# A change to a kernel

A Trainium2 kernel in raw Bass. Each change is traced through the code before it is run; then its result is given, and at the end why.

## The inputs

From the reference program:

~~~python
D_MODEL = 1024
BATCH = 1
SEQ = 512
DEPTH = 1
DEC_BATCH = 1
DEC_SEQ = 64
PAST_LEN = 512
CHUNK = 64
SSM_WIDTH = D_MODEL
SSM_GROUP = 16
SSM_GROUPS = SSM_WIDTH // SSM_GROUP
SSM_STATE = 64
N_HEADS = 16
HEAD_DIM = 64
N_KV_HEADS = 4
Q_PER_KV = N_HEADS // N_KV_HEADS
ATT_WIDTH = N_HEADS * HEAD_DIM
KV_WIDTH = N_KV_HEADS * HEAD_DIM
WINDOW = 128
WIN_CHUNKS = WINDOW // CHUNK
N_MEM = 256
X_HEADS = 4
X_HEAD_DIM = D_MODEL // X_HEADS
X_WIDTH = X_HEADS * X_HEAD_DIM
D_FF = 4 * D_MODEL
EPS = 1e-6
NEG_INF = -1e30
OFF_Q = SSM_WIDTH
OFF_K = OFF_Q + ATT_WIDTH
OFF_V = OFF_K + KV_WIDTH
OFF_GS = OFF_V + KV_WIDTH
OFF_GA = OFF_GS + D_MODEL
IN_WIDTH = OFF_GA + D_MODEL
kernel_name = "hybrid_s5_swa_streaming_step"
~~~

The reference program's inputs, by name, type and shape:

~~~text
x_prompt: float32 [1, 512, 1024]
x_sample: float32 [1, 64, 1024]
mem_prompt: float32 [1, 256, 1024]
cache_win_k: float32 [1, 1, 128, 4, 64]
cache_win_v: float32 [1, 1, 128, 4, 64]
state_ssm_re: float32 [1, 1, 64, 64]
state_ssm_im: float32 [1, 1, 64, 64]
cache_mem_k: float32 [1, 1, 256, 4, 256]
cache_mem_v: float32 [1, 1, 256, 4, 256]
norm_mix_pre: float32 [1, 1024]
norm_mix_post: float32 [1, 1024]
w_in: float32 [1, 1024, 4608]
ssm_a_re: float32 [1, 64, 64]
ssm_a_im: float32 [1, 64, 64]
ssm_log_dt: float32 [1, 64]
ssm_b_re: float32 [1, 64, 64, 16]
ssm_b_im: float32 [1, 64, 64, 16]
ssm_c_re: float32 [1, 64, 16, 64]
ssm_c_im: float32 [1, 64, 16, 64]
ssm_d: float32 [1, 1024]
w_glu: float32 [1, 1024, 1024]
attn_sinks: float32 [1, 16]
p_ssm: float32 [1, 1024, 1024]
p_att: float32 [1, 1024, 1024]
w_out: float32 [1, 1024, 1024]
norm_x_pre: float32 [1, 1024]
norm_x_post: float32 [1, 1024]
norm_mem: float32 [1, 1024]
w_xq: float32 [1, 1024, 1024]
w_xk: float32 [1, 1024, 1024]
w_xv: float32 [1, 1024, 1024]
w_xo: float32 [1, 1024, 1024]
norm_ff_pre: float32 [1, 1024]
norm_ff_post: float32 [1, 1024]
w_ff1: float32 [1, 1024, 4096]
w_ff2: float32 [1, 4096, 1024]
~~~

## The kernel

This version passes the check below. Parts that the changes do not touch are left out, as marked.

~~~python
import math
from contextlib import ExitStack
import concourse.bass as bass
from concourse import mybir
F32 = mybir.dt.float32
F32R = mybir.dt.float32r
I32 = mybir.dt.int32
ACT = mybir.ActivationFunctionType
ALU = mybir.AluOpType
AX = mybir.AxisListType
P = 128
D = 1024
KT = D // P
TP, TS = 512, 64
TT = TP + TS
# ... lines 16 to 20 left out
KV = NKV * HD
PAIRS = 32
SB = 4
NB = TT // SB
NBP = TP // SB
PB = 4
MAGIC = 1.5 * 2.0 ** 23
TWO_PI = 2 * math.pi
C1 = 6.28125
C2 = 0.0019350051879882812
C3 = TWO_PI - C1 - C2
T_Z, T_PATT, T_GLU, T_PSSM, T_WOUT = 0, 36, 44, 52, 60
T_XK, T_XV, T_XQ, T_XO, T_FF = 68, 76, 84, 92, 100
# ... lines 34 to 41 stand in the diff
class Chain:
    def __init__(self, eng, sem):
        self.eng, self.sem, self.base, self.k, self.i, self.per = eng, sem, 0, 0, None, 0
# ... lines 45 to 48 left out
    def enter(self, i, first, per):
        self.base += self.k - first * per
        self.k, self.i, self.per, self.first = 0, i, per, first
    def leave(self, end):
        assert self.k == self.per, (self.k, self.per)
        self.base += end * self.per
        self.k, self.i = 0, None
def build(nc, a):
    ds = bass.ds
    ctx = ExitStack()
    with ctx:
# ... lines 60 to 70 left out
        ident = at(0, "ident", [P, P])
        ones = at(512, "ones", [P, P])
        gains = at(1024, "gains", [P, 64])
        eps = at(1280, "eps", [P, 1])
        halfpi = at(1312, "halfpi", [P, 1])
        sink = at(1344, "sink", [P, 8])
        cidx = at(1376, "cidx", [P, NB])
        cmask = at(1952, "cmask", [P, NB])
        fin = at(2528, "fin", [P, 2, PAIRS, 2])
        init = at(3040, "init", [P, 2, PAIRS])
# ... lines 81 to 96 left out
        sq = at(N0, "sq", [P, 2, TT])
        raw = at(N0 + 2 * TT * 4, "raw", [P, 2, TT])
# ... lines 99 to 110 left out
        def nxt(name, shape, dt=F32):
            n = 4
            for s in shape[1:]:
                n *= s
            r = at(off[0], name, shape, dt)
            off[0] += (n + 31) // 32 * 32
            return r
# ... lines 118 to 139 stand in the diff
        npwi = at(N0 + 4 * TT * 4 + 1024, "npwi", [P, 5, PAIRS])
        thl = at(N0 + 4 * TT * 4 + 1664, "thl", [P, 3, PAIRS])
        earg = raw
# ... lines 143 to 146 left out
        vp = nxt("vp", [P, 9, KV])
        bias = nxt("bias", [P, 8, 192])
# ... lines 149 to 156 left out
        kout = nxt("kout", [P, 2, KV])
        fout = nxt("fout", [PAIRS, 4, P])
# ... lines 159 to 162 left out
        bH = at(S0, "bH", [P, KT, TT], F32R)
        bL = at(S0 + KT * TT * 4, "bL", [P, KT, TT], F32R)
# ... lines 165 to 183 left out
        gp = ctx.enter_context(nc.psum_tensor("gp", [P, 4, 512], F32))
        sp_ = ctx.enter_context(nc.psum_tensor("sp", [P, 4, 512], F32))
        x_copy = nc.dram_tensor("x_scratch", (P, KT * TT), F32).ap()
# ... lines 187 to 192 stand in the diff
        x_spilled = sem("x_spilled")
        x_back = sem("x_back")
        v_read = sem("v_read")
# ... lines 196 to 208 left out
        state_stored = sem("state_stored")
# ... lines 210 to 213 left out
        evac_act = sem("evac_act")
        evac_dve = sem("evac_dve")
        in_h = sem("in_h")
        in_l = sem("in_l")
        raw_ready = sem("raw_ready")
# ... lines 219 to 247 left out
        tab_ps = sem("tab_ps")
        xtab_cp = sem("xtab_cp")
        toep_cp = sem("toep_cp")
# ... lines 251 to 257 stand in the diff
        y_evac = sem("y_evac")
        gelu_done = sem("gelu_done")
        fin_ps = sem("fin_ps")
        fin_cp = sem("fin_cp")
        va_ps = sem("va_ps")
        va_cp = sem("va_cp")
# ... lines 264 to 320 left out
        def _(sp):
# ... lines 322 to 325 left out
            for i, (t0, n) in enumerate(tok):
                src = a["x_prompt"][0, t0:t0 + n, :] if i < 4 else a["x_sample"][0]
# ... lines 328 to 333 left out
            for i, name in enumerate(("ssm_a_re", "ssm_a_im", None, "state_ssm_re", "state_ssm_im")):
                if name:
                    src = a[name][0] if len(a[name].shape) == 3 else a[name][0, 0]
# ... lines 337 to 353 left out
            for t0, name in ((T_PATT, "p_att"), (T_GLU, "w_glu"), (T_PSSM, "p_ssm"), (T_WOUT, "w_out"), (T_XK, "w_xk"),
                             (T_XV, "w_xv"), (T_XQ, "w_xq"), (T_XO, "w_xo")):
                for j in range(8):
                    load_w(t0 + j, j % 2, w_of[name][:, :, j * P:(j + 1) * P])
                    if t0 == T_PATT and j >= 3:
                        load_gate = j - 3
                        if load_gate == 0:
# ... lines 361 to 363 left out
                            sp.wait_ge(y_ps, 8)
# ... lines 365 to 390 left out
            for h in range(2):
# ... lines 392 to 394 left out
                sp.dma_start(a["y_sample"][0][:, c], yst[0:TS, 4, c]).then_inc(stored, 16)
            sp.wait_ge(stored, 16 * 6)
            sp.wait_ge(state_stored, 16 * 8)
            sp.wait_ge(mem_stored, 16 * 2)
        @block.gpsimd
        def _(pool):
# ... lines 401 to 405 left out
            seq(g.tensor_scalar(cmask[:], cidx[:], 1.0, 0.0, ALU.min, ALU.add))
            seq(g.memset(ident[:], 0.0))
            g.affine_select(out=ident[:], in_=ident[:], compare_op=ALU.not_equal, fill=1.0, base=0,
# ... lines 409 to 415 stand in the diff
            def phase_args(m):
                sh = [P, PB, NB]
                th = bk(thl[:, 0, ds(PB * m, PB)], sh)
                tl = bk(thl[:, 1, ds(PB * m, PB)], sh)
                ci = cidx[:].unsqueeze(1).broadcast_to(sh)
                e0 = earg[:, 0].rearrange("p (j c) -> p j c", j=PB)
                e1 = earg[:, 1].rearrange("p (j c) -> p j c", j=PB)
# ... lines 423 to 427 left out
                g.tensor_tensor(e0, e0, e1, ALU.add).then_inc(earg_ready, 1)
            def in_table(m):
                pool.wait_ge(tab_ps, m)
                sh = [P, PB, SB, 16]
                for c, (f0, f1, op) in enumerate(((0, 1, ALU.subtract), (1, 0, ALU.add))):
                    for i, (f, b) in enumerate(((f0, 0), (f1, 1))):
                        fa = fb[:, f, :, ds(PB * m, PB)].rearrange("p s j -> p j s").unsqueeze(3).broadcast_to(sh)
                        ba = btab[:, b, :, ds(PB * m, PB)].rearrange("p k j -> p j k").unsqueeze(2).broadcast_to(sh)
                        last = g.tensor_tensor(prod[:, i, :, 0:SB, :], fa, ba, ALU.mult)
# ... lines 437 to 448 stand in the diff
                    for i, (f, b) in enumerate((f0, f1)):
                        fa = f[:, :, ds(PB * m, PB)].rearrange("p s j -> p j s").unsqueeze(3).broadcast_to(sh)
                        ca = ctab[:, b, ds(PB * m, PB), :].unsqueeze(2).broadcast_to(sh)
                        last = g.tensor_tensor(prod[:, i], fa, ca, ALU.mult)
# ... lines 453 to 458 left out
                last.then_inc(tab_ready, 1)
                pool.wait_ge(tab_ready, m + 1)
# ... lines 461 to 476 stand in the diff
            pool.wait_ge(in_h, KT)
            phase_args(0)
            for m in range(PAIRS // PB):
# ... lines 480 to 487 stand in the diff
                    phase_args(m + 1)
            pool.wait_ge(gemm_done, T_PATT)
            for j in range(2):
                r = slice(64 * j, 64 * j + 64)
# ... lines 492 to 494 left out
            for half in range(2):
                there = slice(64 - 64 * half, 128 - 64 * half)
                g.tensor_copy(kx[64 * half:64 * half + 64], z[there, 16:18, :]).then_inc(kx_ready, 1)
                pool.wait_ge(kx_ready, half + 1)
            pool.wait_ge(va_cp, 6)
            for half in range(2):
                there = slice(64 - 64 * half, 128 - 64 * half)
                g.tensor_copy(ksx[64 * half:64 * half + 64], ks[there]).then_inc(kx_ready, 1)
                pool.wait_ge(kx_ready, half + 3)
            def sum_squares(n):
                for k in range(1, KT):
                    pool.wait_ge(sq_ready, SQUARES[n] + k + 1)
                    g.tensor_tensor(acc[:], acc[:], sq[:, k % 2], ALU.add).then_inc(sq_used, 1)
# ... lines 508 to 511 left out
            for k in range(KT):
                pool.wait_ge(x_part, k + 1)
                g.tensor_tensor(x[:, k, :], x[:, k, :], raw[:, k % 2, :], ALU.add).then_inc(x_done, 1)
# ... lines 515 to 518 left out
        def _(act):
            seq = Chain(act, act_seq)
            s_ = nc.scalar
            def split_h(t, j):
                w, s = j % 2, j % 4
                act.wait_ge(w_loaded[w], 8 * (t - w) + 16)
                if not isinstance(t, int) or t >= 4:
                    act.wait_ge(gemm_done, t - 3)
                s_.activation(wH[s][:], wraw[w][:], ACT.Copy).then_inc(wh_done, 1)
            def result(j):
                return gp[:, 2 * (j % 2):2 * (j % 2) + 2, 0:HT]
# ... lines 530 to 540 left out
            def row_h(i):
                t0, n = tok[i]
# ... lines 543 to 546 left out
                last.then_inc(xh_done, 1) if i < 4 else last.then_inc(in_h, KT)
# ... lines 548 to 550 left out
            s_.activation(gains[:], sp_[:, 3, 0:64], ACT.Copy).then_inc(g_cp, 1)
# ... lines 552 to 559 left out
            def square(n, src, k):
                if k == 0:
                    if n > 1:
                        act.wait_ge(sum_ps, n - 1)
                    s_.activation(acc[:], src, ACT.Square).then_inc(sq_ready, 1)
                else:
                    if k > 2:
                        act.wait_ge(sq_used, ADDS[n] + k - 2)
                    s_.activation(sq[:, k % 2], src, ACT.Square).then_inc(sq_ready, 1)
            def square_for_pe(src, k):
                if k >= 2:
                    act.wait_ge(x4_used, k - 1)
                s_.activation(sq[:, k % 2], src, ACT.Square).then_inc(sq_ready, 1)
# ... lines 573 to 576 left out
            def keep_rstd(n, i):
                act.wait_ge(rstd_ps, n)
                s_.activation(halves(rs[:]), sp_[:, 0:2, 0:HT], ACT.Copy).then_inc(rs_ready, 1)
            def cut_x(gain, k):
                s_.activation(aH[:, k, :], x[:, k, :], ACT.Copy, scale=gains[:, 8 * gain + k:8 * gain + k + 1]).then_inc(in_h, 1)
            n_raw = [0]
            def cut_h(dst, src):
                n_raw[0] += 1
                act.wait_ge(raw_ready, n_raw[0])
                s_.activation(dst, src, ACT.Copy).then_inc(in_h, 1)
            def evac_z(t, j):
                act.wait_ge(gemm_done, t + 1)
                if 8 <= t < 16:
                    q = q4[:, (t - 8) // 2, :, (t % 2) * CH:(t % 2 + 1) * CH]
# ... lines 591 to 596 stand in the diff
                split_h(t + AHEAD, t + AHEAD)
                if t == 0:
                    act.wait_ge(st_ps, 1)
                    s_.activation(dz[:, 0:5, :], sp_[:, 3, 0:160].rearrange("p (i r) -> p i r", i=5), ACT.Copy).then_inc(st_cp, 1)
                if t == 1:
                    act.wait_ge(st_ps, 2)
                    for c in range(2):
                        for q in range(2):
                            src = sp_[0:64, 2 * c + q, :].rearrange("p (r g k) -> p g r k", g=2, k=16)
# ... lines 606 to 610 left out
                if t == 2:
                    act.wait_ge(st_ps, 3)
                    s_.activation(btab[:].rearrange("p c k r -> p c (k r)"), sp_[:, 0:2, :], ACT.Copy).then_inc(st_cp, 1)
# ... lines 614 to 617 left out
                    s_.activation(dz[:, 12], dz[:, 9], ACT.Sin, scale=-0.5, bias=halfpi[:, 0:1]).then_inc(disc_a, 1)
                evac_z(t, t)
                for i in {3: (0, 1), 4: (2, 3), 5: (4,)}.get(t, ()):
                    t0, n = tok[i]
                    for kh in range(2):
                        act.wait_ge(xt_ps, 2 * i + kh + 1)
                        src = sp_[:, (2 * i + kh) % 4, :].rearrange("p (k c) -> p k c", k=4)[:, :, 0:n]
# ... lines 625 to 646 stand in the diff
                    act.wait_ge(gate_stored[j % 2], 8 * (n - j % 2))
# ... lines 648 to 668 stand in the diff
            with nc.allow_non_contiguous_dma(reason="16 sinks, once"):
                for j in range(2):
                    for par in range(2):
                        src = a["attn_sinks"][0].rearrange("(r j p) -> j p r", j=2, p=2)[j, par]
                        act.dma_start(sink[64 * j:64 * j + 64, 4 * par:4 * par + 4],
                                      src.partition_broadcast(64)).then_inc(sink_loaded, 16)
            for i in range(5):
                act.wait_ge(va_ps, i + 1)
                n = 2 if i < 4 else 1
                rows_ = P if i < 4 else TS
                s_.activation(vp[0:rows_, 2 * i:2 * i + n, :],
                              gp[0:rows_, i % 4, 0:n * KV].rearrange("p (i c) -> p i c", i=n), ACT.Copy).then_inc(va_cp, 1)
            act.wait_ge(va_ps, 6)
            s_.activation(kout[:, 0, :], gp[:, 1, 0:KV], ACT.Copy)
            s_.activation(kout[0:TS, 1, :], gp[0:TS, 1, KV:2 * KV], ACT.Copy)
# ... lines 684 to 690 stand in the diff
            act.dma_start(a["win_k_sample"][0, 0, 64:128].rearrange(flat), kout[0:TS, 1, :]).then_inc(state_stored, 16)
            act.dma_start(a["win_v_prompt"][0, 0].rearrange(flat), vp[:, 6, :]).then_inc(state_stored, 16)
            act.dma_start(a["win_v_sample"][0, 0, 64:128].rearrange(flat), vp[0:TS, 8, :]).then_inc(state_stored, 16)
            for i, name in enumerate(("ssm_re_prompt", "ssm_im_prompt", "ssm_re_sample", "ssm_im_sample")):
                act.dma_start(a[name][0, 0].rearrange("(r g) p -> r (g p)", g=2), fout[:, i, :]).then_inc(state_stored, 16)
            def soften(n, b, c0):
                act.wait_ge(m_ready, n + 1)
                for i in range(8):
                    last = s_.activation(sc[b][:, i, c0:192], sc[b][:, i, c0:192], ACT.Exp, bias=negm[:, b, i:i + 1],
                                         accum_out=den[:, b, i:i + 1])
# ... lines 701 to 707 left out
            def band_step(n, b, wide=True, before=True, c0=0):
                for h in range(2):
                    if wide:
                        act.wait_ge(pt_ps, 2 * n + h + 1)
                        s_.activation(pta[b][:, 4 * h:4 * h + 4, :],
                                      sp_[:, 0, :].rearrange("p (i c) -> p i c", i=4), ACT.Copy).then_inc(pta_cp, 1)
                    if h == 0 and before:
                        turned(n - 1)
                if c0 is not None:
                    soften(n + 1, 1 - b, c0)
            soften(0, 0, 128)
            band_step(0, 0, wide=False, before=False, c0=64)
            band_step(1, 1)
            with act.Fori(1, 3) as i:
                for b in range(2):
                    band_step(2 * i + b, b)
# ... lines 724 to 728 left out
            act.wait_ge(state_stored, 16 * 8)
            for k in range(KT):
                s_.activation(aH[:, k, :].rearrange("p (n q) -> p n q", q=CH), att_slab(k), ACT.Copy).then_inc(in_h, 1)
# ... lines 732 to 736 left out
            for j in range(8):
                split_h(T_PATT + j + AHEAD, j + AHEAD)
                if j == 0:
                    gate_sig(0)
                    act.wait_ge(y_evac, 9)
# ... lines 742 to 748 stand in the diff
                split_h(T_GLU + j + AHEAD, j + AHEAD)
                act.wait_ge(gemm_done, T_GLU + j + 1)
                s_.activation(halves(raw[:, j % 2]), result(j), ACT.Sigmoid).then_inc(evac_act, 1)
                cut_h(aH[:, j, :], sq[:, j % 2])
# ... lines 753 to 772 left out
            for j in range(8):
# ... lines 774 to 776 left out
                s_.activation(halves(o[:, j, :]), result(j), ACT.Copy).then_inc(evac_act, 1)
                act.wait_ge(evac_act, ACT_BEFORE[T_WOUT] + j + 1)
# ... lines 779 to 784 left out
            def evac_mem(t, j):
# ... lines 786 to 788 left out
                dst = mkT[:, j, :] if t < T_XV else mvT[:, j % 2, :]
                s_.activation(dst, gp[:, 2 * (j % 2), 0:NMEM], ACT.Copy).then_inc(evac_act, 1)
# ... lines 791 to 802 left out
            for i in range(4):
                act.wait_ge(smk_ps, i + 1)
                s_.activation(smkT[:, 2 * i:2 * i + 2, :],
                              sp_[:, 2 + i % 2, :].rearrange("p (k c) -> p k c", k=2), ACT.Copy).then_inc(smk_cp, 1)
# ... lines 807 to 821 left out
            def cross_out(i):
                t0, n = tok[i]
# ... lines 824 to 878 left out
        def _(dve):
            seq = Chain(dve, dve_seq)
            v = nc.vector
            def split_l(t, j):
                w, s = j % 2, j % 4
                dve.wait_ge(wh_done, t + 1)
                v.tensor_tensor(wL[s][:], wraw[w][:], wH[s][:], ALU.subtract).then_inc(wl_done, 1)
            def result(j):
                return gp[:, 2 * (j % 2):2 * (j % 2) + 2, 0:HT]
# ... lines 888 to 890 left out
            def cut_l(dst, src, h):
                n_in[0] += 1
                dve.wait_ge(in_h, n_in[0])
                v.tensor_tensor(dst, src, h, ALU.subtract).then_inc(in_l, 1)
# ... lines 895 to 904 left out
            def row_l(i):
                t0, n = tok[i]
# ... lines 907 to 967 left out
            for t in range(8):
# ... lines 969 to 1010 left out
                if t == 4:
# ... lines 1012 to 1032 left out
                    tt(d(21), pw[:, 0, 4, :], init[:, 1], ALU.mult)
                    tt(d(22), pw[:, 1, 4, :], init[:, 0], ALU.mult)
                    v.tensor_tensor(a4init[:, 1], d(21), d(22), ALU.add).then_inc(coef_ready, 1)
                    dve.wait_ge(st_ps, 3)
# ... lines 1037 to 1061 stand in the diff
                for i, c in ((0, 0), (2, 1)):
# ... lines 1063 to 1122 stand in the diff
                for j in range(2):
                    head = 4 * (i % 4) + 2 * j + i // 4
                    r = slice(64 * j, 64 * j + 64)
                    last = v.tensor_scalar(bias[r, i, :], dist[r, :], -2.0 ** (-8.0 * (head + 1) / 16), None, ALU.mult)
# ... lines 1127 to 1173 left out
            band_step(8, 0, ahead=False)
            dve.wait_ge(state_stored, 16 * 8)
            for k in range(KT):
# ... lines 1177 to 1183 stand in the diff
            for j in range(8):
# ... lines 1185 to 1191 stand in the diff
                dve.wait_ge(gsig_ready, 8 + j + 1)
                dve.wait_ge(gemm_done, T_PSSM + j + 1)
                v.tensor_tensor(halves(sq[:, j % 2]), result(j), halves(gsig[:, j % 2]), ALU.mult).then_inc(evac_dve, 1)
                dve.wait_ge(evac_dve, 8 + j + 1)
                dve.wait_ge(in_l, n_in[0])
                v.tensor_tensor(raw[:, j % 2], sq[:, j % 2], m1[:, j, :], ALU.add).then_inc(raw_ready, 1)
# ... lines 1198 to 1216 left out
            def kv_out(i):
                dve.wait_ge(kvt_ps, i + 1)
                dst = mk if i < 8 else mv
# ... lines 1220 to 1235 left out
            for j in range(8):
# ... lines 1237 to 1239 left out
                v.tensor_tensor(halves(xq[:, j, :]), result(j), halves(rs[:]), ALU.mult).then_inc(evac_dve, 1)
            def cross_max(i):
# ... lines 1242 to 1247 left out
                ps = gp[0:n, 2 * (i % 2):2 * (i % 2) + 2, :].rearrange("p b (h c) -> p b h c", h=2)
# ... lines 1249 to 1260 left out
            for i in range(5):
# ... lines 1262 to 1265 left out
                t0, n = tok[i]
# ... lines 1267 to 1305 left out
        def _(pe):
            mm = nc.tensor.matmul
            tr = nc.tensor.transpose
# ... lines 1309 to 1352 left out
            def z_slab(t, j, ready=None):
                free = None if isinstance(t, int) and t < 2 else (evac_act, t - 1)
                gemm(t, j, aH, aL, free, ready, ((0, 256), (256, 320)) if isinstance(t, int) and 8 <= t < 16 else ((0, HT), (HT, HT)))
            for t in range(8):
# ... lines 1357 to 1377 left out
                for i in {3: (0, 1), 4: (2, 3), 5: (4,)}.get(t, ()):
# ... lines 1379 to 1381 left out
                    for kh in range(2):
                        if i >= 2:
                            pe.wait_ge(xt_cp, 2 * i + kh - 3)
                        for k in range(4):
# ... lines 1386 to 1433 stand in the diff
                    pe.wait_ge(s_read, n)
                for kv in range(4):
                    for par in range(2):
                        r = slice(64 * par, 64 * par + 64)
# ... lines 1438 to 1441 left out
            def k_keys(n, c0):
                c = slice(CH * n - 2 * CH + c0, CH * n + CH)
# ... lines 1444 to 1462 stand in the diff
                    pe.wait_ge(va_cp, i // 2 - 3)
                n = P if i < 8 else TS
                for h in range(2):
                    last = tr(gp[0:n, (i // 2) % 4, (i % 2) * KV + h * P:(i % 2) * KV + (h + 1) * P],
                              z[:, 18 + h, CH * i:CH * i + n], ident[:])
                if i % 2 or i == 8:
                    last.then_inc(va_ps, 1)
            pe.wait_ge(cache_loaded, 32)
            pe.wait_ge(va_cp, 3)
            for h in range(2):
                tr(gp[:, 1, h * P:(h + 1) * P], z[:, 16 + h, TP - P:TP], ident[:])
                tr(gp[0:TS, 1, KV + h * P:KV + (h + 1) * P], z[:, 16 + h, TP:TT], ident[:])
                last = tr(gp[:, 2, h * P:(h + 1) * P], ck[:, h * P:(h + 1) * P], ident[:])
# ... lines 1476 to 1485 stand in the diff
                if not isinstance(n, int) or n >= 1:
                    pe.wait_ge(att_done, n)
                else:
                    pe.wait_ge(va_cp, 7)
# ... lines 1490 to 1492 left out
            def band_step(n, b, wide, narrow, v_wide, v_narrow, scores):
# ... lines 1494 to 1517 left out
                if narrow:
                    pe.wait_ge(ptb_cp, 2 if isinstance(n, int) and n == 0 else 2 * n)
# ... lines 1520 to 1528 left out
            def v_pair(n):
                return lambda c: vp[:, ds(n, 1), c].rearrange("p o c -> p (o c)")
            def v_one(n):
                return lambda c: vp[0:64, ds(n, 1), c].rearrange("p o c -> p (o c)")
            band_scores(1, 1, 64, k_keys(1, 64))
            pe.wait_ge(y_evac, 9)
            band_step(0, 0, False, True, None, v_one(0), lambda: band_scores(2, 0, 0, k_keys(2, 0)))
            band_step(1, 1, True, False, v_pair(0), None, lambda: band_scores(3, 1, 0, k_keys(3, 0)))
            for n in range(2, 6):
                band_step(n, n % 2, True, True, v_pair(n - 2), v_one(n),
                          lambda: band_scores(n + 2, n % 2, 0, k_keys(n + 2, 0)))
# ... lines 1540 to 1564 left out
            def kv_turn(i):
                pe.wait_ge(evac_act, ACT_BEFORE[T_XK] + i + 1)
                if i >= 2:
                    pe.wait_ge(kvt_cp, i - 1)
                src = mkT[:, i, :] if i < 8 else mvT[:, i % 2, :]
# ... lines 1570 to 1596 left out
            def cross_scores(i):
                t0, n = tok[i]
# ... lines 1599 to 1693 left out
            for k in range(KT):
# ... lines 1695 to 1697 left out
                for i, (t0, n) in enumerate(tok):
                    dst = gp[0:n, 2 * (k % 2) + i // 4, (i % 4) * P:(i % 4 + 1) * P]
# ... lines 1700 to 1726 left out
~~~

## The check

Each version is built for the chip and then run in the instruction-level simulator with its race detector on. The run must end, and the outputs must be finite and agree with the reference within bounds. A version can fail by a data race, a semaphore race, a deadlock, NaN or inf, wrong values, a read of memory that it has not written, or a refusal by the build. The simulator fills memory that was never written with NaN and refuses most reads of bytes that still belong to an earlier tile.

## Change 1, to the kernel above

~~~diff
--- before.py
+++ after.py
@@ -34,8 +34,7 @@
 QUARTERS = 4
 T_END = T_FF + 16 * QUARTERS
 AHEAD = 3
-SSM_SLABS = {m: list(range(12 + 4 * m, 16 + 4 * m)) for m in range(-1, 5)}
-SSM_SLABS[5], SSM_SLABS[6] = [32, 33], [34, 35]
+SSM_SLABS = {m: list(range(12 + 3 * m, 15 + 3 * m)) for m in range(8)}
 G_MIX_PRE, G_MIX_POST, G_X_PRE, G_X_POST, G_MEM, G_FF_PRE, G_FF_POST, G_D = range(8)
 VEC_ROWS = ("norm_mix_pre", "norm_mix_post", "norm_x_pre", "norm_x_post", "norm_mem", "norm_ff_pre", "norm_ff_post",
             "ssm_d")
@@ -118,22 +117,23 @@
         btab = nxt("btab", [P, 2, 16, PAIRS])
         ctab = nxt("ctab", [P, 2, PAIRS, 16])
         pw = nxt("pw", [P, 2, 5, PAIRS])
-        xm = nxt("xm", [P, 2, PB, SB, 32])
+        xm = nxt("xm", [P, 2, SB, PB, 32])
         zm = [nxt("zm0", [P, 2, PB, SB + 1, 32])]
         dz = at(off[0], "dz", [P, 32, PAIRS])
-        xt = nxt("xt", [P, 2, PB, P])
-        toep = [nxt("toep0", [P, PB, P])]
+        xt = nxt("xt", [P, 2, SB, P])
+        toep = [nxt("toep0", [P, P])]
         rho = [nxt("rho0", [P, PB, NB])]
         prod = nxt("prod", [P, 2, PB, SB + 1, 16])
         braw = at(off[0], "braw", [PAIRS, 2, P, 16])
         rot = nxt("rot", [P, 4, PB, NB])
         hs = nxt("hs", [P, 2, PB, NB + 1])
-        ub, er, ei = ([nxt(f"{n}0", [P, PB, NB])] for n in ("ub", "er", "ei"))
+        er, ei = ([nxt(f"{n}0", [P, PB, NB])] for n in ("er", "ei"))
         assert off[0] <= S0 + 52700, off[0] - S0
         off[0] = X0
         zm.append(nxt("zm1", [P, 2, PB, SB + 1, 32]))
-        toep.append(nxt("toep1", [P, PB, P]))
-        for n, l in (("rho", rho), ("ub", ub), ("er", er), ("ei", ei)):
+        zm.append(nxt("zm2", [P, 2, PB, SB + 1, 32]))
+        toep.append(nxt("toep1", [P, P]))
+        for n, l in (("rho", rho), ("er", er), ("ei", ei)):
             l.append(nxt(f"{n}1", [P, PB, NB]))
         assert off[0] <= A0
         fb = at(N0 + 4 * TT * 4, "fb", [P, 2, SB, PAIRS])
@@ -187,6 +187,11 @@
         gates = nc.dram_tensor("gates_scratch", (16, P, TT), F32).ap()
         def att_slab(k):
             return q4[:, k // 2, :, (k % 2) * CH:(k % 2 + 1) * CH]
+        Y0, T0 = 2 * NB, 3 * NB
+        v_slot = [sp_[:, :, c * NB:(c + 1) * NB] for c in range(2)]
+        y_slot = sp_[:, :, Y0:Y0 + NB]
+        def by_time(ap):
+            return ap.rearrange("p (s c) -> p c s", s=SB)
         def sem(name):
             return ctx.enter_context(nc.semaphore(name))
         x_loaded = [sem(f"x_loaded{i}") for i in range(5)]
@@ -251,7 +256,6 @@
         earg_ready = sem("earg_ready")
         trig_ready = sem("trig_ready")
         e_ready = sem("e_ready")
-        u_built = sem("u_built")
         v_ps = sem("v_ps")
         h_ready = sem("h_ready")
         y_ps = sem("y_ps")
@@ -409,7 +413,6 @@
                             pattern=[[-1, P]], channel_multiplier=1).then_inc(const_ready, 1)
             g.memset(xm[:], 0.0)
             g.memset(zm[0][:], 0.0)
-            g.memset(toep[0][:], 0.0)
             seq(g.memset(fin[:], 0.0))
             def bk(ap, shape):
                 return ap.unsqueeze(len(ap.shape)).broadcast_to(shape)
@@ -437,12 +440,12 @@
                     seq(last)
                     for h in range(2):
                         r = slice(64 * h, 64 * h + 64)
-                        seq(g.tensor_tensor(xm[r, c, :, :, 16 * h:16 * h + 16], prod[r, 0, :, 0:SB, :],
+                        seq(g.tensor_tensor(xm[r, c, :, :, 16 * h:16 * h + 16].rearrange("p s j k -> p j s k"), prod[r, 0, :, 0:SB, :],
                                             prod[r, 1, :, 0:SB, :], op))
             def out_table(m):
-                if m >= 2:
-                    pool.wait_ge(y_ps, m - 1)
-                zb = zm[m % 2]
+                if m >= 3:
+                    pool.wait_ge(y_ps, m - 2)
+                zb = zm[m % 3]
                 sh = [P, PB, SB + 1, 16]
                 sets = (((pw[:, 0], 0), (pw[:, 1], 1), ALU.subtract), ((npwi[:], 0), (pw[:, 0], 1), ALU.subtract))
                 for c, (f0, f1, op) in enumerate(sets):
@@ -461,16 +464,10 @@
             def e_table(m):
                 if m >= 2:
                     pool.wait_ge(h_ready, m - 1)
-                eim, erm = ei[m % 2], er[m % 2]
                 pool.wait_ge(trig_ready, m + 1)
                 e0 = earg[:, 0].rearrange("p (j c) -> p j c", j=PB)
                 e1 = earg[:, 1].rearrange("p (j c) -> p j c", j=PB)
-                g.tensor_tensor(eim[:], e0, e1, ALU.mult)
-                seq(g.tensor_tensor(erm[:], e0, e0, ALU.mult))
-                g.tensor_scalar(eim[:], eim[:], 2.0, 0.0, ALU.mult, ALU.add)
-                g.tensor_scalar(erm[:], erm[:], -2.0, 1.0, ALU.mult, ALU.add)
-                g.tensor_tensor(rho[m % 2][:], bk(thl[:, 2, ds(PB * m, PB)], [P, PB, NB]),
-                                cmask[:].unsqueeze(1).broadcast_to([P, PB, NB]), ALU.mult).then_inc(e_ready, 1)
+                g.tensor_tensor(ei[m % 2][:], e0, e1, ALU.mult).then_inc(e_ready, 1)
                 pool.wait_ge(e_ready, m + 1)
             pool.wait_ge(coef_ready, 1)
             pool.wait_ge(st_cp, 3)
@@ -480,8 +477,8 @@
                 in_table(m)
                 if m == 1:
                     pool.wait_ge(x_spilled, 16)
-                    g.memset(toep[1][:], 0.0)
-                    seq(g.memset(zm[1][:], 0.0))
+                    g.memset(zm[1][:], 0.0)
+                    seq(g.memset(zm[2][:], 0.0))
                 out_table(m)
                 e_table(m)
                 if m < 7:
@@ -591,6 +588,9 @@
                     for h, (n0, n) in enumerate(((0, 4), (4, 5))):
                         last = s_.activation(q[:, n0:n0 + n], gp[:, 2 * (j % 2) + h, 0:n * CH].rearrange("p (n q) -> p n q", q=CH), ACT.Copy)
                     last.then_inc(evac_act, 1)
+                elif t < 8:
+                    s_.activation(z[:, t, :].rearrange("p (s h c) -> p h c s", s=SB, h=2),
+                                  result(j).rearrange("p h (c s) -> p h c s", s=SB), ACT.Copy).then_inc(evac_act, 1)
                 else:
                     s_.activation(halves(z[:, t, :]), result(j), ACT.Copy).then_inc(evac_act, 1)
             for t in range(8):
@@ -625,22 +625,18 @@
                         s_.activation(x[:, 4 * kh:4 * kh + 4, t0:t0 + n], src, ACT.Copy).then_inc(xt_cp, 1)
             def trig(m):
                 act.wait_ge(earg_ready, m + 1)
+                if m >= 2:
+                    act.wait_ge(h_ready, m - 1)
+                for j in range(PB):
+                    s_.activation(rho[m % 2][:, j, :], cmask[:], ACT.Copy, scale=thl[:, 2, PB * m + j:PB * m + j + 1])
                 seq(s_.activation(earg[:, 1], earg[:, 0], ACT.Abs))
+                s_.activation(er[m % 2][:].rearrange("p j c -> p (j c)"), earg[:, 1], ACT.Sin, scale=-TWO_PI, bias=halfpi[:, 0:1])
                 s_.activation(earg[:, 1], earg[:, 1], ACT.Sin, scale=-math.pi, bias=halfpi[:, 0:1])
                 s_.activation(earg[:, 0], earg[:, 0], ACT.Sin, scale=math.pi).then_inc(trig_ready, 1)
             trig(0)
-            def u_build(m, b):
-                if not isinstance(m, int) or m >= 1:
-                    act.wait_ge(v_ps, m)
-                act.wait_ge(evac_act, 8)
-                for j in range(PB):
-                    src = z[32 * j:32 * j + 32, ds(m, 1), :].rearrange("p o (c s) -> p (o s) c", s=SB)
-                    for s in range(SB):
-                        last = s_.activation(ub[b][32 * s:32 * s + 32, j, :], src[:, s], ACT.Copy)
-                last.then_inc(u_built, 1)
             def xt_copy(m):
                 act.wait_ge(tab_ps, m + 1)
-                s_.activation(xt[:].rearrange("p c j q -> p c (j q)"), sp_[:, 0:2, :], ACT.Copy).then_inc(xtab_cp, 1)
+                s_.activation(xt[:].rearrange("p c (a s) q -> p (c a) (s q)", a=2), sp_[:, :, 0:2 * P], ACT.Copy).then_inc(xtab_cp, 1)
             def evac_gate(t, j, n):
                 act.wait_ge(gemm_done, t + 1)
                 if not isinstance(n, int) or n >= 2:
@@ -648,21 +644,27 @@
                 s_.activation(halves(sq[:, j % 2]), result(j), ACT.Copy).then_inc(evac_act, 1)
                 act.wait_ge(evac_act, t + 1)
                 act.dma_start(gates[ds(n, 1)].rearrange("o p c -> p (o c)"), sq[:, j % 2]).then_inc(gate_stored[j % 2], 16)
-            def ssm_step(m, slabs, spill):
-                for i, t in enumerate(slabs):
+            def z_out(t):
+                if t < 20:
+                    evac_z(t, t)
+                else:
+                    evac_gate(t, t, t - 20)
+            def ssm_step(m):
+                for i, t in enumerate(SSM_SLABS[m]):
                     split_h(t + AHEAD, t + AHEAD)
-                    if i == 0:
-                        u_build(m + 1, (m + 1) % 2)
-                    if i == len(slabs) - 1 and m < 6:
-                        trig(m + 2)
-                    if spill:
-                        evac_gate(t, t, t - 20)
-                    else:
-                        evac_z(t, t)
-                    if i == len(slabs) // 2 - 1:
+                    z_out(t)
+                    if i == 1 and m < 7:
                         xt_copy(m + 1)
-            for m in range(-1, 7):
-                ssm_step(m, SSM_SLABS[m], m >= 2)
+                if m < 6:
+                    trig(m + 2)
+            for t in range(8, 12):
+                split_h(t + AHEAD, t + AHEAD)
+                z_out(t)
+                if t == 9:
+                    xt_copy(0)
+            trig(1)
+            for m in range(8):
+                ssm_step(m)
             act.wait_ge(tab_ps, 8)
             act.dma_start(cv[:], a["cache_win_v"][0, 0].rearrange("w h d -> w (h d)")).then_inc(cache_loaded, 16)
             act.dma_start(ck[:], a["cache_win_k"][0, 0].rearrange("w h d -> w (h d)")).then_inc(cache_loaded, 16)
@@ -684,7 +686,7 @@
             s_.activation(ks[:, :, 0:128], gp[:, 2, 0:256].rearrange("p (h c) -> p h c", h=2), ACT.Copy)
             s_.activation(ks[:, :, 128:192], z[:, 16:18, TP:TT], ACT.Copy).then_inc(va_cp, 1)
             act.wait_ge(va_ps, 7)
-            s_.activation(fout[:], sp_[0:PAIRS, 3, :].rearrange("p (i c) -> p i c", i=4), ACT.Copy).then_inc(va_cp, 1)
+            s_.activation(fout[:].rearrange("p (b i) c -> p b (i c)", b=2), sp_[0:PAIRS, 0:2, 0:2 * P], ACT.Copy).then_inc(va_cp, 1)
             act.wait_ge(va_cp, 7)
             flat = "w h d -> w (h d)"
             act.dma_start(a["win_k_prompt"][0, 0].rearrange(flat), kout[:, 0, :]).then_inc(state_stored, 16)
@@ -742,7 +744,7 @@
                     for k in range(KT):
                         s_.activation(z[:, k, :], z[:, k, :], ACT.Gelu_apprx_tanh).then_inc(gelu_done, 1)
                     act.wait_ge(gelu_done, 8)
-                s_.activation(bH[:, j, :], z[:, j, :], ACT.Copy).then_inc(in_h, 1)
+                s_.activation(bH[:, j, :].rearrange("p (c s) -> p c s", s=SB), by_time(z[:, j, :]), ACT.Copy).then_inc(in_h, 1)
                 if j:
                     gate_sig(j)
             for j in range(8):
@@ -1037,25 +1039,21 @@
                     v.memset(hs[:, :, :, 0:1], 0.0).then_inc(y_evac, 1)
             def b4(ap, m):
                 return ap[:, ds(PB * m, PB)].unsqueeze(2)
-            def toep_out(m, b):
+            def toep_out(m):
                 dve.wait_ge(tab_ps, m + 1)
-                ps = sp_[0:32, 2, :].rearrange("p (j c) -> p j c", j=PB)
-                for s in range(SB):
-                    last = v.tensor_copy(toep[b][32 * s:32 * s + 32, :, 32 * s:P], ps[:, :, 0:P - 32 * s])
-                last.then_inc(toep_cp, 1)
-            def turn_in(m, b):
+                if m >= 2:
+                    dve.wait_ge(y_ps, m - 1)
+                v.tensor_copy(toep[m % 2][:].rearrange("p (b c) -> p b c", b=2), sp_[:, 0:2, T0:T0 + 64]).then_inc(toep_cp, 1)
+            def turn_in(m):
                 dve.wait_ge(v_ps, m + 1)
                 dve.wait_ge(e_ready, m + 1)
-                sh = "p j c -> p (j c)"
-                vr = sp_[:, 0:2, 0:2 * NB]
-                vi = sp_[:, 2:4, 0:2 * NB]
-                e_r = er[b][:].rearrange(sh).rearrange("p (b c) -> p b c", b=2)
-                e_i = ei[b][:].rearrange(sh).rearrange("p (b c) -> p b c", b=2)
-                r = [rot[:, i].rearrange(sh).rearrange("p (b c) -> p b c", b=2) for i in range(4)]
+                vr, vi = v_slot
+                e_r, e_i = er[m % 2][:], ei[m % 2][:]
+                r = [rot[:, i] for i in range(4)]
                 v.tensor_tensor(r[0], vr, e_r, ALU.mult)
-                v.tensor_tensor(r[1], vi, e_i, ALU.mult)
+                v.scalar_tensor_tensor(r[1], vi, 2.0, e_i, ALU.mult, ALU.mult)
                 v.tensor_tensor(r[2], vi, e_r, ALU.mult)
-                v.tensor_tensor(r[3], vr, e_i, ALU.mult).then_inc(v_read, 1)
+                v.scalar_tensor_tensor(r[3], vr, 2.0, e_i, ALU.mult, ALU.mult).then_inc(v_read, 1)
                 dve.wait_ge(v_read, m + 1)
                 v.tensor_tensor(r[0], r[0], r[1], ALU.add)
                 seq(v.tensor_tensor(r[2], r[2], r[3], ALU.subtract))
@@ -1063,60 +1061,43 @@
                     w = rot[:, i, :, NBP:NBP + 1]
                     last = v.tensor_tensor(w, w, b4(a4init[:, c], m), ALU.add)
                 seq(last)
-            def scan_and_turn(m, b):
+            def scan_and_turn(m):
+                b = m % 2
                 sh = "p j c -> p (j c)"
                 v.tensor_tensor_scan(rot[:, 1].rearrange(sh), rho[b][:].rearrange(sh), rot[:, 0].rearrange(sh), 0.0,
                                      ALU.mult, ALU.add)
                 seq(v.tensor_tensor_scan(rot[:, 3].rearrange(sh), rho[b][:].rearrange(sh), rot[:, 2].rearrange(sh), 0.0,
                                          ALU.mult, ALU.add))
                 v.tensor_tensor(rot[:, 0], rot[:, 1], er[b][:], ALU.mult)
-                seq(v.tensor_tensor(rot[:, 2], rot[:, 3], ei[b][:], ALU.mult))
+                seq(v.scalar_tensor_tensor(rot[:, 2], rot[:, 3], 2.0, ei[b][:], ALU.mult, ALU.mult))
+                if m:
+                    y_out(m - 1)
                 v.tensor_tensor(hs[:, 0, :, 1:NB + 1], rot[:, 0], rot[:, 2], ALU.subtract)
-                v.tensor_tensor(rot[:, 1], rot[:, 1], ei[b][:], ALU.mult)
+                v.scalar_tensor_tensor(rot[:, 1], rot[:, 1], 2.0, ei[b][:], ALU.mult, ALU.mult)
                 seq(v.tensor_tensor(rot[:, 3], rot[:, 3], er[b][:], ALU.mult))
                 seq(v.tensor_tensor(hs[:, 1, :, 1:NB + 1], rot[:, 1], rot[:, 3], ALU.add))
-                v.tensor_copy(fin[:, :, ds(PB * m, PB), 0:1], hs[:, :, :, NBP:NBP + 1])
-                seq(v.tensor_copy(fin[:, :, ds(PB * m, PB), 1:2], hs[:, :, :, NB:NB + 1]))
-                v.tensor_copy(hs[:, :, :, NBP:NBP + 1], init[:, :, ds(PB * m, PB)].unsqueeze(3)).then_inc(h_ready, 1)
+                v.tensor_copy(fin[:, :, PB * m:PB * m + PB, 0:1], hs[:, :, :, NBP:NBP + 1])
+                seq(v.tensor_copy(fin[:, :, PB * m:PB * m + PB, 1:2], hs[:, :, :, NB:NB + 1]))
+                v.tensor_copy(hs[:, :, :, NBP:NBP + 1], init[:, :, PB * m:PB * m + PB].unsqueeze(3)).then_inc(h_ready, 1)
             def y_out(m):
                 dve.wait_ge(y_ps, m + 1)
-                for j in range(PB):
-                    r = slice(32 * j, 32 * j + 32)
-                    zu = z[r, ds(m, 1), :].rearrange("p o (c s) -> p (o s) c", s=SB)
-                    for s in range(SB):
-                        last = v.scalar_tensor_tensor(zu[:, s], zu[:, s], gains[r, ds(8 * G_D + m, 1)],
-                                                      sp_[32 * s:32 * s + 32, j // 2, (j % 2) * NB:(j % 2 + 1) * NB],
-                                                      ALU.mult, ALU.add)
-                last.then_inc(y_evac, 1)
-            def ssm_step(m, b, slabs):
-                short = len(slabs) == 2
-                for j in range(4):
-                    if not short:
-                        split_l(slabs[j] + AHEAD, j + AHEAD)
-                    elif j >= 2:
-                        split_l(slabs[j - 2] + AHEAD, slabs[j - 2] + AHEAD)
-                    if j == 0:
-                        turn_in(m, b)
-                    if j == 1:
-                        scan_and_turn(m, b)
-                    if j == 2:
-                        toep_out(m + 1, 1 - b)
-                    if j == 3:
-                        y_out(m)
+                u = z[:, m, :].rearrange("p (s c) -> p s c", s=SB)
+                v.scalar_tensor_tensor(u, u, gains[:, 8 * G_D + m:8 * G_D + m + 1], y_slot, ALU.mult, ALU.add).then_inc(y_evac, 1)
+            def ssm_step(m):
+                t0 = SSM_SLABS[m][0] + AHEAD
+                turn_in(m)
+                split_l(t0, t0)
+                scan_and_turn(m)
+                split_l(t0 + 1, t0 + 1)
+                if m < 7:
+                    toep_out(m + 1)
+                split_l(t0 + 2, t0 + 2)
             for t in range(8, 12):
                 split_l(t + AHEAD, t + AHEAD)
                 if t == 10:
-                    toep_out(0, 0)
-            with dve.Fori(0, 2) as i:
-                seq.enter(i, 0, 2 * 7)
-                for b in range(2):
-                    m = 2 * i + b
-                    ssm_step(m, b, [12 + 4 * m + j for j in range(4)])
-            seq.leave(2)
-            for m in range(4, 7):
-                ssm_step(m, m % 2, SSM_SLABS[m])
-            turn_in(7, 1)
-            scan_and_turn(7, 1)
+                    toep_out(0)
+            for m in range(8):
+                ssm_step(m)
             dve.wait_ge(dist_ready, 1)
             seq(v.scalar_tensor_tensor(dist[:], dist[:], -1.0, dist[:], ALU.mult, ALU.max))
             for i in range(8):
@@ -1177,7 +1158,8 @@
                 cut_l(aL[:, k, :].rearrange("p (n q) -> p n q", q=CH), att_slab(k), aH[:, k, :].rearrange("p (n q) -> p n q", q=CH))
             for j in range(8):
                 split_l(T_PATT + j + AHEAD, j + AHEAD)
-                cut_l(bL[:, j, :], z[:, j, :], bH[:, j, :])
+                natural = "p (c s) -> p c s"
+                cut_l(bL[:, j, :].rearrange(natural, s=SB), by_time(z[:, j, :]), bH[:, j, :].rearrange(natural, s=SB))
                 dve.wait_ge(gsig_ready, j + 1)
                 dve.wait_ge(gemm_done, T_PATT + j + 1)
                 v.tensor_tensor(halves(m1[:, j, :]), result(j), halves(gsig[:, j % 2]), ALU.mult).then_inc(evac_dve, 1)
@@ -1185,7 +1167,8 @@
                 split_l(T_GLU + j + AHEAD, j + AHEAD)
                 dve.wait_ge(evac_act, ACT_BEFORE[T_GLU] + j + 1)
                 dve.wait_ge(in_l, n_in[0])
-                v.tensor_tensor(sq[:, j % 2], raw[:, j % 2], z[:, j, :], ALU.mult).then_inc(raw_ready, 1)
+                v.tensor_tensor(sq[:, j % 2].rearrange(natural, s=SB), raw[:, j % 2].rearrange(natural, s=SB), by_time(z[:, j, :]),
+                                ALU.mult).then_inc(raw_ready, 1)
                 cut_l(aL[:, j, :], sq[:, j % 2], aH[:, j, :])
             for j in range(8):
                 split_l(T_PSSM + j + AHEAD, j + AHEAD)
@@ -1386,48 +1369,61 @@
                             c = (4 * kh + k) * P
                             last = tr(sp_[:, (2 * i + kh) % 4, k * P:k * P + n], xin[0:n, i, c:c + P], ident[0:n, 0:n])
                         last.then_inc(xt_ps, 1)
-            def table(m, b, first=False):
+            def table(m):
                 pe.wait_ge(tab_ready, m + 1)
-                if first:
+                if m == 0:
                     pe.wait_ge(xt_cp, 10)
                 else:
                     pe.wait_ge(v_read, m)
+                    pe.wait_ge(toep_cp, m)
+                    pe.wait_ge(y_evac, m)
                 for c in range(2):
-                    for j in range(PB):
-                        tr(sp_[:, c, j * P:(j + 1) * P], xm[:, c, j].rearrange("p s k -> p (s k)"), ident[:])
-                for j in range(PB):
+                    for q in range(SB):
+                        i = SB * c + q
+                        tr(sp_[:, i // 2, (i % 2) * P:(i % 2 + 1) * P], xm[:, c, q].rearrange("p j k -> p (j k)"), ident[:])
+                for h in range(2):
                     for c in range(2):
-                        last = mm(sp_[0:32, 2, j * P:(j + 1) * P], xm[:, c, j, SB - 1, :],
-                                  zm[b][:, c, j, 0:SB, :].rearrange("p s k -> p (s k)"), start=(c == 0), stop=(c == 1))
+                        for j in range(PB):
+                            last = mm(sp_[32 * j:32 * j + 32, h, T0:T0 + 64], xm[:, c, SB - 1, j, :],
+                                      zm[m % 3][:, c, j, 2 * h:2 * h + 2, :].rearrange("p s k -> p (s k)"),
+                                      start=(c == 0), stop=(c == 1), tile_position=(0, 32 * j))
                 last.then_inc(tab_ps, 1)
-            def inputs(m, b):
+            def inputs(m):
                 pe.wait_ge(xtab_cp, m + 1)
                 pe.wait_ge(toep_cp, m + 1)
-                pe.wait_ge(u_built, m + 1)
-                for c in (1, 0):
-                    if c == 0:
-                        pe.wait_ge(y_evac, m + 1)
-                    for j in range(PB):
-                        last = mm(sp_[:, 2 * c + j // 2, (j % 2) * NB:(j % 2 + 1) * NB], xt[:, c, j, :], ub[b][:, j, :],
-                                  start=True, stop=True)
+                pe.wait_ge(evac_act, 8)
+                for c in range(2):
+                    for q in range(SB):
+                        for j in range(PB):
+                            r = slice(32 * j, 32 * j + 32)
+                            last = mm(sp_[:, j, c * NB:(c + 1) * NB], xt[r, c, q, :], z[r, m, q * NB:(q + 1) * NB],
+                                      start=(q == 0), stop=(q == SB - 1), tile_position=(32 * j, 0))
                 last.then_inc(v_ps, 1)
-            def outputs(m, b, last_one=False):
+            def outputs(m):
                 pe.wait_ge(h_ready, m + 1)
-                if not last_one:
-                    pe.wait_ge(xtab_cp, m + 2)
-                for j in range(PB):
-                    dst = sp_[:, j // 2, (j % 2) * NB:(j % 2 + 1) * NB]
+                if m < 7:
+                    pe.wait_ge(v_read, m + 2)
+                pe.wait_ge(y_evac, m + 1)
+                def y(q, j):
+                    return sp_[32 * j:32 * j + 32, q, Y0:Y0 + NB]
+                for q in range(SB):
                     for c in range(2):
-                        mm(dst, zm[b][:, c, j, 1:SB + 1, :].rearrange("p s k -> p (s k)"), hs[:, c, j, 0:NB],
-                           start=(c == 0), stop=False)
-                    last = mm(dst, toep[b][:, j, :], ub[b][:, j, :], start=False, stop=True)
+                        for j in range(PB):
+                            mm(y(q, j), zm[m % 3][:, c, j, q + 1, :], hs[:, c, j, 0:NB], start=(c == 0), stop=False,
+                               tile_position=(0, 32 * j))
+                for q in range(SB):
+                    for n in range(q + 1):
+                        for j in range(PB):
+                            r = slice(32 * j, 32 * j + 32)
+                            last = mm(y(q, j), toep[m % 2][r, 32 * n:32 * n + 32], z[r, m, (q - n) * NB:(q - n + 1) * NB],
+                                      start=False, stop=(n == q), tile_position=(32 * j, 32 * j))
                 last.then_inc(y_ps, 1)
             z_slab(8, 0)
             z_slab(9, 1)
-            table(0, 0, first=True)
+            table(0)
             z_slab(10, 2)
             z_slab(11, 3)
-            inputs(0, 0)
+            inputs(0)
             def band_scores(n, b, c0, keys):
                 pe.wait_ge(kx_ready, 4 if n == 8 else 2)
                 if n >= 1:
@@ -1444,19 +1440,19 @@
                 return lambda kv, par: (z[:, 16 + kv // 2, c] if kv % 2 == par else kx[:, kv // 2, c])
             def sample_keys(kv, par):
                 return (ks if kv % 2 == par else ksx)[:, kv // 2, :]
-            def ssm_step(m, b, slabs):
-                half = len(slabs) // 2
-                j0 = slabs[0] if isinstance(slabs[0], int) else 0
-                for j in range(half):
-                    z_slab(slabs[j], j0 + j)
-                table(m + 1, 1 - b)
-                z_slab(slabs[half], j0 + half)
-                outputs(m, b)
-                if half == 2:
-                    z_slab(slabs[3], 3)
-                inputs(m + 1, 1 - b)
-            for m in range(7):
-                ssm_step(m, m % 2, SSM_SLABS[m])
+            def ssm_step(m):
+                a, b, c = SSM_SLABS[m]
+                z_slab(a, a)
+                if m:
+                    outputs(m - 1)
+                z_slab(b, b)
+                if m < 7:
+                    table(m + 1)
+                z_slab(c, c)
+                if m < 7:
+                    inputs(m + 1)
+            for m in range(8):
+                ssm_step(m)
             pe.wait_ge(evac_act, T_PATT)
             for i in range(9):
                 if i % 2 == 0 and i >= 8:
@@ -1476,10 +1472,10 @@
             last.then_inc(va_ps, 1)
             pe.wait_ge(va_cp, 6)
             band_scores(0, 0, 128, k_keys(0, 128))
-            outputs(7, 1, last_one=True)
+            outputs(7)
             for w in range(2):
                 for c in range(2):
-                    last = tr(sp_[0:PAIRS, 3, (2 * w + c) * P:(2 * w + c + 1) * P], fin[:, c, :, w], ident[:])
+                    last = tr(sp_[0:PAIRS, w, c * P:(c + 1) * P], fin[:, c, :, w], ident[:])
             last.then_inc(va_ps, 1)
             def turn_out(n, b):
                 pe.wait_ge(o_cp, n + 1)
~~~

### Trace

1. The hunks, in order.
 - `SSM_SLABS`: eight lists of three slabs, 12..35.
 - Allocation: `xm`, `xt` are s-major, `toep` is [P, P], `ub` goes, `zm2` is added, and rho1/er1/ei1 sit at X0.
 - PSUM: `v_slot` is columns 0:288 of `sp_` banks 0..3, `y_slot` 288:432 of banks 0..3, T0 432.
 - Semaphores: `u_built` goes.
 - Pool: `toep` memsets go; `zm` rotates by 3; `e_table` keeps only ei.
 - ACT: z slabs 0..7 are stored s-major; `trig` writes rho and er; `xt_copy` reads all four banks; three slabs per step; `fout` reads banks 0,1; bH is stored in natural order.
 - DVE: `toep_out`, `turn_in`, `scan_and_turn`, `y_out` and the loop are rewritten; cuts use `by_time`.
 - PE: `table`, `inputs`, `outputs`, `ssm_step` are rewritten; the fin transposes go to banks 0,1.

2. Space. TT = 576, NB = 144, Y0 = 288, T0 = 432, and T0+64 = 496, inside 512. X0 region: zm1 5120, zm2 5120, toep1 512, and rho1, er1, ei1 2304 each, 17664 in all. x itself is 8·576·4 = 18432, so this fits. At S0 `toep0` shrinks by 1536 and `ub0` by 2304. `braw` (16384 from rot) now covers er0 and 224 bytes of ei0. `trig(0)` comes after ACT has waited `st_ps` 2 and 3, so the reads of braw are finished. Closed.

3. Is the s-major z consistent? "p (s h c)" gives index 144s + 72h + c for time 288h + 4c + s, which is block 72h + c. `by_time` turns z back for bH, bL and the gated product. Gelu is elementwise. Consistent.

4. Table algebra. Transpose i = 4c+q lands in bank 2c + q//2, half q%2; `xt_copy` reads bank (c a), half s, with q = 2a+s. It matches. `inputs` sums over q with xt[r, c, q] (K=32 rows of pair j) against z block q. The Toeplitz lags are n = 0,1 in bank 0 and n = 2,3 in bank 1. `toep[r, 32n:...]` times block q-n gives each output q its lags 0..q, as the shifted copies did. `zm[..., q+1, :]` equals rows 1:SB+1. The values hold.

5. Trigonometry. er = sin(π/2 − 2π|e|) = cos 2πe; ei = sin πe · cos πe is half of sin 2πe. All four products with ei carry 2.0. rho is cmask scaled by the [P,1] `thl` entry, a form `cut_x` uses. `seq` separates Abs from its readers.

6. Accumulation bits. In `inputs` each bank j holds one open group: c=0 ends before c=1 starts. In `table` and `outputs` the interleaved groups start in different quadrants, and the Trainium skill's PSUM page says starts clear per bank and quadrant. Toeplitz terms in `outputs` use start=False after c=0,1 of the same (q, j), with no start between. Closed.

7. Waits at a middle trip, m=3 (slabs 21,22,23).
 - PE runs gemm 21, then `outputs(2)`: h_ready 3, v_read 4, y_evac 3.
 - DVE `turn_in(3)` gives v_read 4 from v_ps 4, which PE issued in step 2.
 - `scan_and_turn(3)` calls `y_out(2)`, met by y_ps 3.
 - `table(4)` waits tab_ready 5, v_read 4, toep_cp 4, y_evac 4; y_out(2) makes y_evac 4 (one from the hs memset).
 - ACT `xt_copy(4)` waits tab_ps 5, after gemm 22. `trig(5)` waits h_ready 4 and earg_ready 6; pool reaches `phase_args(5)` after e_table(4), whose trig_ready 5 came at the end of step 2.
 - First trip: `outputs` is skipped and table(1) waits y_evac 1. Last: step 7 waits v_read 8 for outputs(6); y_out(6) runs inside scan 7.
 No cycle. zm reuse waits y_ps m-2, right for three slots; toep reuse waits y_ps m-1, right for two. hs is rewritten only after y_out(m-1) saw y_ps m.

8. Does `trig(1)` write rho1 and er1 over x before the spill ends? It waits earg_ready 2, which pool gives in trip 0, before `pool.wait_ge(x_spilled, 16)` in trip 1. The old ACT write to ub1 waited only v_ps 1 in the printed lines and was also in x. Whatever orders the spill lies in lines left out, and the new write is slightly earlier. This stays open as a possible race.

9. Bank use in the loop. Table writes wait for y_evac and v_read; outputs wait for v_read m+2, so PE is kept off banks the DVE reads. After tab_ps m+2, however, ACT `xt_copy(m+1)` reads `sp_[:, :, 0:2 * P]` (banks 0..3) and DVE `toep_out(m+1)` reads `sp_[:, 0:2, T0:T0 + 64]` (banks 0,1). Each waits only tab_ps, and neither waits the other. Formerly ACT read banks 0,1 and DVE bank 2. The Trainium skill's PSUM page states that two readers on one bank and quadrant collide even at disjoint columns. This is a first bank conflict, at every m.

10. Row tiles in `outputs`: (32j, 32j) tiles write bank q in different quadrants. The measured collision is within one quadrant, though the vendor sentence on that page is per bank. Each quadrant j sees only row tile j here. Left as a lesser risk.

11. The tail. `outputs(7)` ends with y_ps 8. PE then immediately issues `tr(sp_[0:PAIRS, w, c * P:(c + 1) * P], ...)` into banks 0,1, quadrant 0, with no wait between. y_ps 8 also frees `y_out(7)`; its call is in left-out lines, but `pe.wait_ge(y_evac, 9)` shows it exists. That reads `y_slot`, banks 0..3, all partitions. Columns 0:256 and 288:432 are disjoint, so no bytes are lost by address, but the bank and quadrant are the same. Before, the transposes used bank 3 and y_out read banks 0,1. The wait y_evac 9 comes only after the transposes and band_scores(1). PE write against DVE read is therefore unordered on one bank. The later ACT `fout` copy of banks 0,1 also has no printed order with y_out(7).

12. Weighing. Values, buffer rotation and waits trace clean. The faults are bank sharing: ACT against DVE from the first table, and PE against DVE at the tail. Both are certain as missing orders; whether each is reported depends on how the checker treats disjoint columns of one bank. The spill question adds to the same class. The forecast is a race of the bank-conflict kind, first at `xt_copy(0)` with `toep_out(0)` or, if two reads are let through, at the fin transposes.

Verdict before the run: it fails with a data race (chance of passing: 36 in 100).

### Result

The version failed with a data race.

~~~text
PsumBankConflict: PSUM bank conflict (core 0): Activation READ(sp) and the earlier DVE READ(sp) both use PSUM bank 4, partitions 0-31, and nothing orders them: the earlier instruction is DVE instruction #179 and engine Activation is only synchronized with DVE instructions through #161.
Prior Instruction I-2812 : DVE TensorCopy wait:S[tab_ps]>=2 out=[dt.float32@toep1_set:[[128, 128], [1, 128]]] in=[dt.float32@sp_set+432:[[2048, 128], [512, 2], [1, 64]]]  update:S[toep_cp]++1
Current Instruction I-1149 : ACT Activation wait:S[tab_ps]>=2 out=[dt.float32@xt_set:[[1024, 128], [1, 1024]]] in=[dt.float32@sp_set:[[2048, 128], [512, 4], [1, 256]], 0, 1, 0] func=ActivationFunctionType.Copy  update:S[xtab_cp]++1
~~~

## Trying a fix

Step 9 found this fault. PSUM bank 4 is bank 0 of `sp`: the DVE `toep_out(1)` read at `sp_set+432` (I-2812, instruction #179) and the ACT `xt_copy(1)` read (I-1149) both wait only `tab_ps` 2. ACT knows DVE only through #161.

~~~diff
--- before.py
+++ after.py
@@ -626,4 +626,6 @@
             def trig(m):
                 act.wait_ge(earg_ready, m + 1)
+                if m == 1:
+                    act.wait_ge(x_spilled, 16)
                 if m >= 2:
                     act.wait_ge(h_ready, m - 1)
@@ -1042,4 +1044,5 @@
             def toep_out(m):
                 dve.wait_ge(tab_ps, m + 1)
+                dve.wait_ge(xtab_cp, m + 1)
                 if m >= 2:
                     dve.wait_ge(y_ps, m - 1)
@@ -1473,9 +1476,12 @@
             pe.wait_ge(va_cp, 6)
             band_scores(0, 0, 128, k_keys(0, 128))
-            outputs(7)
+            pe.wait_ge(h_ready, 8)
+            pe.wait_ge(y_evac, 8)
             for w in range(2):
                 for c in range(2):
                     last = tr(sp_[0:PAIRS, w, c * P:(c + 1) * P], fin[:, c, :, w], ident[:])
             last.then_inc(va_ps, 1)
+            pe.wait_ge(va_cp, 7)
+            outputs(7)
             def turn_out(n, b):
                 pe.wait_ge(o_cp, n + 1)
~~~

`toep_out` now follows `xt_copy`; the reverse order would deadlock at table 0, where `split_l(13)` needs an ACT split issued after `xt_copy(0)`. At the tail the fin transposes and the `fout` copy finish before `outputs(7)` frees `y_out(7)`. The `x_spilled` wait closes step 8, at the risk of a deadlock if the left-out spill is issued late. A further fault hidden behind the first remains possible, but the printed waits form no cycle. Chance of passing: 70 in 100.

The patched version passed the check.

The run confirms the `toep_out` hunk, which cures the fault; nothing was run on a chip. It gives up the overlap of the two copies, and `outputs(7)` now waits for the `fout` copy. At m=0 the new wait adds nothing, as `wh_done` 14 already orders the pair. The `x_spilled` and tail hunks rest on a left-out spill and a left-out `y_out(7)`; neither was tested alone, so neither is proven needed.

## Why change 1 failed

The rule is in the Trainium skill's PSUM page: ScalarE and VectorE reads at once on one bank and quadrant collide even in disjoint columns, raising an error and returning wrong data. The old kernel was protected by placement: ACT read banks 0 and 1 of `sp_`, DVE read bank 2. A chip would be harmed when the reads overlap.

The trace in hindsight. Step 9 decided it. Its "at every m" holds for the loop, where the pair is `xt_copy(m+1)` with `toep_out(m+1)`. The pair of the first table lies before the loop and is ordered, since `toep_out(0)` follows `split_l(13)`, whose `wh_done` 14 comes from ACT after `xt_copy(0)`. False in step 9: "Each waits only tab_ps"; from m=2 `toep_out(m)` waits `y_ps` too, a PE count that does not order it with ACT. Step 12's "from the first table" and "first at `xt_copy(0)` with `toep_out(0)`" are wrong: the first unordered pair is `xt_copy(1)` with `toep_out(1)`.

Step 11 rested on a left-out `y_out(7)` call, so step 12's "Both are certain" is too strong for the tail. The failing run stopped earlier and did not show its fault. In the patched version the transposes and the `fout` copy come before `outputs(7)`, so that conflict cannot arise there. Step 8 is wrong that the old write to ub1 waited only `v_ps` 1 in the printed lines: the old `u_build` also has `act.wait_ge(evac_act, 8)`. On its doubt: the patched version adds a wait on `x_spilled`.

Step 10's row-tile doubt passed in the simulator, which settles nothing about the chip. Its "Each quadrant j sees only row tile j here" is too strong: the `zm` matmuls of `outputs`, with `tile_position=(0, 32 * j)` and all 128 rows, write the same bank and quadrant.

To carry over. When a change repacks PSUM so that two engines use different columns of one bank, list the accesses, reads and writes, per bank and quadrant, and look for an order, direct or through other waits, between each pair on different engines at every trip, since skewed prologue trips may be ordered when later ones are not.
